# A change to a kernel

A Trainium2 kernel in raw Bass. Each change is traced through the code before it is run; then its result is given, and at the end why.

## The inputs

From the reference program:

~~~python
D_MODEL = 2048
BATCH = 1
SEQ = 256
DEPTH = 2
DEC_BATCH = 8
DEC_SEQ = 8
PAST_LEN = 256
PAGE_SIZE = 128
N_EVEN = (DEPTH + 1) // 2
N_ODD = DEPTH // 2
W_LRU = D_MODEL // 2
H_LRU = 16
BLK_LRU = W_LRU // H_LRU
CONV_LRU = 4
LRU_C = 8.0
H_ATT = 8
DV = (D_MODEL // 2) // H_ATT
DH = DV // 2
W_ATT = H_ATT * DV
W_IN_EVEN = 3 * W_ATT + 2 * W_LRU
W_OUT_EVEN = W_ATT + W_LRU
W_SC = D_MODEL
SC_CONV = 3
D_FF = 4 * D_MODEL
ROPE_THETA = 10000.0
RMS_EPS = 1e-6
Q_BLOCK = 128
NEG_INF = -1e30
kernel_name = "hybrid_rglru_diffattn_shortconv_decode_step"
~~~

The reference program's inputs, by name, type and shape:

~~~text
x_prompt: float32 [1, 256, 2048]
x_sample: float32 [8, 8, 2048]
cache_k: float32 [1, 20, 128, 8, 128]
cache_v: float32 [1, 20, 128, 8, 128]
state_lru_h: float32 [1, 8, 1024]
state_lru_conv: float32 [1, 8, 3, 1024]
state_sconv: float32 [1, 8, 2, 2048]
page_table: int32 [8, 2]
c_prompt: float32 [1, 2048]
c_sample: float32 [8, 2048]
norm_mix: float32 [2, 2048]
norm_mlp: float32 [2, 2048]
ada_mix_w: float32 [2, 2048, 6144]
ada_mix_b: float32 [2, 6144]
ada_mlp_w: float32 [2, 2048, 6144]
ada_mlp_b: float32 [2, 6144]
mlp_w1: float32 [2, 2048, 8192]
mlp_w2: float32 [2, 8192, 2048]
w_in_even: float32 [1, 2048, 5120]
w_out_even: float32 [1, 2048, 2048]
lru_conv_w: float32 [1, 4, 1024]
lru_conv_b: float32 [1, 1024]
lru_wa: float32 [1, 16, 64, 64]
lru_ba: float32 [1, 16, 64]
lru_wx: float32 [1, 16, 64, 64]
lru_bx: float32 [1, 16, 64]
lru_lam: float32 [1, 1024]
q_norm: float32 [1, 64]
k_norm: float32 [1, 64]
lambda_q1: float32 [1, 64]
lambda_k1: float32 [1, 64]
lambda_q2: float32 [1, 64]
lambda_k2: float32 [1, 64]
subln: float32 [1, 128]
w_in_odd: float32 [1, 2048, 6144]
sconv_w: float32 [1, 3, 2048]
w_out_odd: float32 [1, 2048, 2048]
~~~

## The kernel

This version passes the check below. Parts that the changes do not touch are left out, as marked.

~~~python
from contextlib import ExitStack, contextmanager
import numpy as np
import concourse.bass as bass
from concourse import mybir
F32 = mybir.dt.float32
F32R = mybir.dt.float32r
I32 = mybir.dt.int32
ALU = mybir.AluOpType
ACT = mybir.ActivationFunctionType
AX_X = mybir.AxisListType.X
P = 128
D = 2048
KT = D // P
# ... lines 14 to 16 left out
NC = 1 + NB
# ... lines 18 to 20 left out
FF = 8192
BLOCKS = FF // D
# ... lines 23 to 98 left out
    def up(self, n=1):
        self.off += n
        return self.now
@contextmanager
def looped(eng, lo, hi, per):
    if hi - lo == 1:
        yield lo
        return
    before = [(t, t.base, t.off) for t in per]
    with eng.Fori(lo, hi) as i:
        for t, base, off in before:
            t.base, t.off = base + i * per[t], off - lo * per[t]
        yield i
    for t, base, off in before:
        added = t.off - (off - lo * per[t])
        assert added == per[t], f"a turn adds {added}, not {per[t]}"
        t.base, t.off = base, off + (hi - lo) * per[t]
def trunk_kernel(nc, A, O):
    with ExitStack() as ctx:
# ... lines 118 to 130 left out
        TILE = 4 * T
# ... lines 132 to 135 left out
        RU = region(2 * KT * TILE)
        u_hi = at("u_hi", RU, [P, KT, T], F32R)
        u_lo = at("u_lo", RU + KT * TILE, [P, KT, T], F32R)
# ... lines 139 to 144 left out
        wide_later = at("wide_later", RW, [P, WIDE, D])
# ... lines 146 to 180 left out
        xtok = at("xtok", RH, [P, 3, D])
# ... lines 182 to 186 left out
        srow = at("srow", RH + 24576, [16, D])
        ytok = at("ytok", RH, [P, 3, D])
# ... lines 189 to 198 left out
        a_qn = at("a_qn", RH + 24576 + 7680, [P, 2, T])
        a_t1 = at("a_t1", RH + 24576 + 10240, [P, 2, T])
        a_t2 = at("a_t2", RH + 24576 + 12800, [P, 2, T])
        p_s = at("p_s", RM, [P, 2, 2, 384])
        p_t = at("p_t", RM + 6144, [P, 2, 384])
        s_kT = at("s_kT", RM, [P, H, PAST])
        s_q = at("s_q", RM + 8192, [P, H, 32])
        s_s = at("s_s", RM + 12800, [P, T])
        s_pt = at("s_pt", RH + 8192, [P, 3, H, 32])
        l_x2 = at("l_x2", RM, [P, 2, T])
        g_tmp = at("g_tmp", RM + 2 * TILE, [P, 2, T])
        l_a = at("l_a", RM + 4 * TILE, [P, 2, T])
        l_m = at("l_m", RM + 6 * TILE, [P, 2, T])
        l_d = at("l_d", RM + 8 * TILE, [P, 2, T])
        wgate = at("wgate", RU + 16 * TILE, [P, 2, LT, P])
        lrow = at("lrow", RM, [36, WL])
        l_g = at("l_g", RM + 4096, [P, 2, 2, T])
        l_b = at("l_b", RM + 10 * TILE, [P, 2, NB])
        srow_out = at("srow_out", RM, [18, D])
# ... lines 218 to 224 stand in the diff
            return wide_first[:, n] if n < FIRST - 2 else narrow[:, 2 * n - 2 * (FIRST - 2):2 * n - 2 * (FIRST - 2) + 2, :]
        narrow_row = narrow.rearrange("p k n -> p (k n)")
        def C(name, rows=P):
            return const[0:rows, COL[name][0]:COL[name][1]]
        def p_sum(r):
            return aux[:, 0, SEQ * r:SEQ * r + SEQ]
        def qk_tile(i):
            return 8 + i if i < 8 else i - 8
        def tok_bank(n):
            return (mm[:, 2, 0, :], aux[:, 0, :])[n % 2]
        def V(name, n=0):
            return vec[:, ROW[name] + n:ROW[name] + n + 1]
        names = set()
        def sems(text):
            out = [sem(n) for n in text.split()]
            assert not names & set(text.split())
            names.update(text.split())
            return out if len(out) > 1 else out[0]
        landed = [sem(f"landed{s}") for s in range(SLOTS)]
# ... lines 244 to 251 left out
        wide_used, narrow_used = sems("wide_used narrow_used")
# ... lines 253 to 255 left out
        vec_steps = sems("vec_steps")
# ... lines 257 to 261 left out
        ada_copied, fold_done, ada_turned, mod_ready = sems("ada_copied fold_done ada_turned mod_ready")
# ... lines 263 to 275 left out
        o_sq, o_ms, o_log, o_root, o_ready = sems("o_sq o_ms o_log o_root o_ready")
        gate_zero, gate_in = sems("gate_zero gate_in")
        l_conv, l_gates, l_tr, l_t, l_root, l_stage, l_rowT, l_row = sems("l_conv l_gates l_tr l_t l_root l_stage l_rowT l_row")
        g_poly, g_tanh = sems("g_poly g_tanh")
        y_val, y_hi = sems("y_val y_hi")
        c_copied = sem("c_copied")
        st_rowT, st_row = sems("st_rowT st_row")
        yt_t, y_even, y_odd = sems("yt_t y_even y_odd")
        stored = sems("stored")
        block = ctx.enter_context(nc.Block())
        def slab(W, row, col):
            def at_chunk(s):
                return W[row + 512 * s:row + 512 * (s + 1), bass.ds(col, COLS)].rearrange("(k p) n -> p k n", p=P)
            return at_chunk
        def ada_slab(W, k, col):
            return W[256 * k:256 * (k + 1), bass.ds(col, GCOLS)].rearrange("(k p) n -> p k n", p=P)
        def ada_burst(W, k, col):
            return W[P * k:P * (k + 4), bass.ds(col, GCOLS)].rearrange("(k p) n -> p k n", p=P)
        def ada_rows(W, row, part):
            return W[bass.ds(row, P), bass.ds(part * D, D)]
# ... lines 296 to 302 stand in the diff
        OPENING = [0, 4, 1, 5, 2, 6, 3, 7, 8, 9]
        BURSTS = [2, 2, 1, 1, 1, 1, 0, 0]
        @block.sync
        def _(sp):
            K, KW, KN = Tally(), Tally(), Tally()
            def load(src):
                slot = K.off % SLOTS
                if not (isinstance(K.now, int) and K.now < SLOTS):
                    sp.wait_ge(lo_ready, K.now - 3)
                sp.dma_start(raw[:, slot, :, :], src).then_inc(landed[slot], 16)
                K.up()
            def load_quad(src):
                for s in range(SLOTS):
                    load(src(s))
            def ada_first(n):
                slot = n % FIRST
                if n >= FIRST:
                    sp.wait_ge(first_used, n - (FIRST - 1))
                sp.dma_start(first_slot(n), ada_slab(ADA[0], n % 8, OPENING[n // 8] * GCOLS)
                             ).then_inc(first_in[slot], 16)
            def ada_wide(a, part):
                for n in range(KT):
                    slot = KW.now % WIDE
                    if KW.now >= WIDE:
                        sp.wait_ge(wide_used, KW.now - (WIDE - 1))
                    sp.dma_start(wide_later[:, slot], ada_rows(ADA[a], P * n, part)).then_inc(wide_in[slot], 16)
                    KW.up()
            def ada_narrow(a, g, tiles):
                if not (isinstance(KN.now, int) and KN.now == 0):
                    sp.wait_ge(narrow_used, KN.now)
                sp.dma_start(narrow[:, :, :], ada_burst(ADA[a], tiles[0], g * GCOLS)).then_inc(narrow_in, 16)
                KN.up()
            def turn_with_ada(src1, a, g, after):
                sources = [src1(s) for s in range(SLOTS)]
                if after is not None:
# ... lines 338 to 342 left out
            def turn_with_part(src1, a, part, row, after):
                sources = [src1(s) for s in range(SLOTS)]
                if after is not None:
                    sources += [after(s) for s in range(SLOTS)]
                for n in range(4):
                    sp.wait_ge(narrow_used, KN.now)
                    sp.dma_start(narrow_row, ada_rows(ADA[a], row + P * n, part)).then_inc(narrow_in, 16)
                    KN.up()
                    for src in sources[2 * n:2 * n + 2]:
                        load(src)
            def matrix(W, pairs, first=0):
                with looped(sp, first, pairs, {K: 4}) as j:
                    load_quad(slab(W, 0, j * COLS))
            W_IN = A["w_in_even"][0]
            def w_in_turns(first, last, a, part, after):
                with looped(sp, first, last, {K: 8, KN: 4}) as j:
                    turn_with_part(slab(W_IN, 0, j * (2 * COLS) + COLS), a, part, j * (4 * P) - first * (4 * P),
                                   slab(W_IN, 0, (j + 1) * (2 * COLS)))
                turn_with_part(slab(W_IN, 0, last * (2 * COLS) + COLS), a, part, (last - first) * (4 * P), after)
# ... lines 362 to 364 left out
                ada_first(n)
            load(opening[0])
            ada_first(15)
            for c in range(1, 4):
                load(opening[c])
            n = 16
            for c in range(32):
                for _ in range(2 * BURSTS[c % 8]):
                    ada_first(n)
                    n += 1
                load(opening[c + 4])
            sp.wait_ge(first_used, 80 - 80 % FIRST)
            turn_with_ada(slab(W_IN, 0, COLS), 0, 10, slab(W_IN, 0, 2 * COLS))
            turn_with_ada(slab(W_IN, 0, 3 * COLS), 0, 11, slab(W_IN, 0, 4 * COLS))
            w_in_turns(2, 5, 1, 0, None)
            halves = [slab(A["w_out_even"][0], 0, j * COLS) for j in range(2)]
            for s in (2, 3):
                load(halves[0](s))
            for s in (2, 3):
# ... lines 384 to 390 stand in the diff
                    load(half(s))
            matrix(A["w_out_even"][0], 8, 2)
            def mlp_weights(layer):
                return A["mlp_w1"][layer], A["mlp_w2"][layer].rearrange("(b s k p) n -> b s p k n", b=BLOCKS, s=SLOTS, p=P)
            def inward(W2, b, j):
                return lambda s: W2[bass.ds(b, 1), s, :, :, bass.ds(j * COLS, COLS)].rearrange("o p k n -> p (o k) n")
            def feed_forward(layer, b):
                W1, W2 = mlp_weights(layer)
                with looped(sp, 0, KT // 2, {K: 4}) as j:
                    load_quad(slab(W1, 0, b * D + j * COLS))
                with looped(sp, 0, KT // 2, {K: 4}) as j:
                    load_quad(inward(W2, b, j))
            def feed_with_ada(b, a, part, after):
                W1, W2 = mlp_weights(0)
                with looped(sp, 0, 3, {K: 8, KN: 4}) as j:
                    turn_with_part(slab(W1, 0, b * D + j * (2 * COLS) + COLS), a, part, j * (4 * P),
# ... lines 407 to 421 stand in the diff
                    load_quad(slab(A["w_in_odd"][0], 0, end + (part * D - COLS)))
            matrix(A["w_out_odd"][0], 8)
            with looped(sp, 0, BLOCKS, {K: 64}) as b:
                feed_forward(1, b)
        @block.gpsimd
        def _(pool):
            stores = [0]
            def store(dst, src):
                pool.dma_start(dst, src).then_inc(stored, 16)
                stores[0] += 1
            pool.dma_start(ptab[:, :], A["page_table"].rearrange("(o a) c -> o (a c)", o=1)).then_inc(tab_in, 16)
            pool.wait_ge(first_used, 80)
            pool.memset(wgate[:, :, :, :], 0.0).then_inc(gate_zero, 1)
            pool.wait_ge(gate_zero, 1)
            for n, w in enumerate((A["lru_wa"], A["lru_wx"])):
                for half in range(2):
                    pool.dma_start(wgate[64 * half:64 * half + 64, n, :, 64 * half:64 * half + 64],
                                   w[0].rearrange("(t a) i j -> a i t j", a=2)[half]).then_inc(gate_in, 16)
            for n, (kp, ks, tok) in enumerate(((O["v_p"], O["v_s"], vtok), (O["k_p"], O["k_s"], ktok))):
# ... lines 441 to 482 left out
        def _(act):
            K, G, U, AG, AF, AN = Tally(), Tally(), Tally(), Tally(), Tally(), Tally()
            N = [0]
            fn = nc.scalar.activation
            def split(n=4):
                for _ in range(n):
                    slot = K.off % SLOTS
                    act.wait_ge(landed[slot], (K.now - slot) * 4 + 16)
                    if not (isinstance(K.now, int) and K.now < SLOTS):
                        act.wait_ge(chunk_used, K.now - 3)
                    fn(w_hi[:, slot], raw[:, slot], ACT.Copy).then_inc(hi_ready, 1)
                    K.up()
            def multiplied(ahead=4):
                act.wait_ge(chunk_used, K.now - ahead)
            def ada_out(opening=False):
                if opening:
                    act.wait_ge(first_used, AF.up(8))
                else:
                    act.wait_ge(narrow_used, AN.up(4))
                if not (isinstance(AG.now, int) and AG.now == 0):
                    act.wait_ge(fold_done, AG.now)
                fn(ares[:, :], acc, ACT.Copy).then_inc(ada_copied, 1)
                AG.up()
# ... lines 506 to 509 left out
            for n in range(2):
                half = slice(D // 2 * n, D // 2 * n + D // 2)
# ... lines 512 to 570 left out
            def root():
                act.wait_ge(sq_summed, N[0] + 1)
                fn(rstd[:, :], aux[:, 0, 0:T], ACT.Ln, scale=1.0 / D, bias=C("eps")).then_inc(norm_log, 1)
# ... lines 574 to 602 left out
            def rounds(n):
                with looped(act, 0, n, {K: 4}):
                    split()
            def mlp(last):
                def hidden(r, j, ahead=4):
# ... lines 608 to 610 left out
                    fn(u_hi[:, bass.ds(j, 2), :], mtmp[:, r], ACT.Copy).then_inc(u_hi_ready, 1)
                    U.up()
                def block_(ahead):
                    with looped(act, 0, 4, {K: 8, U: 2}) as i:
                        split()
                        hidden(0, i * 4)
                        split()
                        hidden(1, i * 4 + 2)
                    rounds(7 + ahead)
                with looped(act, 0, BLOCKS - last, {K: 64, U: 8}):
                    block_(1)
                if last:
                    block_(0)
# ... lines 624 to 725 left out
            fn(small[:, 1, 12:16], small[:, 1, 12:16], ACT.Exp, scale=-0.5).then_inc(s_root, 1)
            def mixed(n):
                first = 4 * n if n < 2 else 16 + 4 * n
                fn(h_hi[:, 4 * n:4 * n + 4, :], pj[:, first:first + 4, :], ACT.Copy).then_inc(y_hi, 1)
            def squared(i):
                if i >= 2:
                    act.wait_ge(o_ms, i - 1)
                fn(l_g[:, 0, i % 2, 0:SEQ], pj[:, i, 0:SEQ], ACT.Square).then_inc(o_sq, 1)
            def rooted(i):
                act.wait_ge(o_ms, i + 1)
                if i >= 2:
                    act.wait_ge(o_ready, i - 1)
                fn(l_g[:, 1, i % 2, 0:SEQ], (mm[:, 2, 1], aux[:, 0])[i % 2][:, 0:SEQ], ACT.Ln, scale=1.0 / DV,
                   bias=C("eps")).then_inc(o_log, 1)
                act.wait_ge(o_log, i + 1)
                fn(l_g[:, 1, i % 2, 0:SEQ], l_g[:, 1, i % 2, 0:SEQ], ACT.Exp, scale=-0.5).then_inc(o_root, 1)
            act.wait_ge(stored, 64)
            act.wait_ge(y_val, 4)
            mixed(2)
# ... lines 745 to 751 stand in the diff
            for i in range(1, H):
                if i + 1 < H:
                    squared(i + 1)
                rooted(i)
                if i in (2, 4):
                    split(1)
                if i == 4:
                    act.wait_ge(s_out, 1)
                    act.wait_ge(o_ready, 4)
                    mixed(0)
            split(2)
            act.wait_ge(o_ready, H)
            mixed(1)
            split(2)
            rounds(1)
            act.wait_ge(l_rowT, 1)
            fn(lrow[:, 0:512], mm[0:36, 2, 0, :], ACT.Copy)
            fn(lrow[:, 512:1024], aux[0:36, 0, :], ACT.Copy).then_inc(l_row, 1)
            rounds(6)
# ... lines 771 to 775 left out
            G.off = 44 + 8 + 32
            with looped(act, 0, KT // 2, {K: 12, G: 3}) as j:
# ... lines 778 to 781 left out
                G.up(3)
                act.wait_ge(pair_free, G.now + 2)
                fn(u_hi[:, bass.ds(j * 2, 2), :], mtmp[:, 1], ACT.Copy).then_inc(u_hi_ready, 1)
# ... lines 785 to 801 left out
        def _(dve):
            K, G, U, steps = Tally(), Tally(), Tally(), Tally()
            G.off = 2
# ... lines 805 to 811 left out
            def split(n=4):
                for _ in range(n):
                    slot = K.off % SLOTS
                    dve.wait_ge(hi_ready, K.now + 1)
                    v.tensor_tensor(w_lo[:, slot], raw[:, slot], w_hi[:, slot].bitcast(F32), ALU.subtract
                                    ).then_inc(lo_ready, 1)
                    K.up()
# ... lines 819 to 853 left out
            AG, AT, X, R, SQ = Tally(), Tally(), Tally(), Tally(), Tally()
            X.off = 1
            def ada_bias(a, g):
                AG.up()
                dve.wait_ge(fold_done, AG.now)
                bias = vec[:, bass.ds(g * 4 + ADA_B[a], 4)].unsqueeze(2).broadcast_to([P, 4, NC])
                v.tensor_tensor(mod[:, a, bass.ds(g * 4, 4), :], folded.rearrange("p (t c) -> p t c", c=NC), bias,
                                ALU.add).then_inc(mod_ready, 1)
            def ada_part(a, part, bank, *done):
                dve.wait_ge(*done)
                dve.wait_ge(mod_ready, AG.now)
                AG.up()
                AT.up()
                v.transpose(ares[:, :], bank).then_inc(ada_turned, 1)
                dve.wait_ge(ada_turned, AT.now)
                bias = vec[:, bass.ds(part * KT + ADA_B[a], KT)].unsqueeze(2).broadcast_to([P, KT, NC])
                v.scalar_tensor_tensor(mod[:, a, bass.ds(part * KT, KT), :],
                                       ares.rearrange("p (t c) -> p t c", c=32)[:, :, 0:NC], 0.5, bias, ALU.mult, ALU.add
                                       ).then_inc(mod_ready, 1)
# ... lines 873 to 900 left out
            def norm_block(b):
                dve.wait_ge(mod_ready, 2 * b + 2)
# ... lines 903 to 1000 left out
            def gathered(p, c):
# ... lines 1002 to 1015 left out
                G.up()
# ... lines 1017 to 1035 left out
            def residual(r, j, n, ahead=4, squares=False):
                multiplied(ahead)
                dve.wait_ge(x_ready, X.now)
                gate = mod[:, n, bass.ds(j + 2 * KT, 2), 1:NC]
                step(v.tensor_tensor(gated_s[:, :, :].rearrange("p t (b q) -> p t b q", b=NB),
                                     mm[:, r, :, SEQ:T].rearrange("p t (b q) -> p t b q", b=NB),
                                     gate.unsqueeze(3).broadcast_to([P, 2, NB, DS]), ALU.mult))
                for m in range(2):
                    x = xT[:, bass.ds(j + m, 1), 0:SEQ].rearrange("p o t -> p (o t)")
                    g = mod[:, n, bass.ds(j + m + 2 * KT, 1), 0:1].rearrange("p o c -> p (o c)")
                    ins = v.scalar_tensor_tensor(x, mm[:, r, m, 0:SEQ], g, x, ALU.mult, ALU.add)
                ins.then_inc(pair_free, 1)
                settle()
                x = xT[:, bass.ds(j, 2), SEQ:T]
                v.tensor_tensor(x, x, gated_s[:, :, :], ALU.add).then_inc(x_ready, 1)
                G.up()
                X.up()
                if squares:
                    square(j, squares == "last")
            def last_pairs(n):
                split()
                residual(0, 12, n, squares=True)
                split(3)
                dve.wait_ge(mod_ready, MOD_READY[N[0]])
                amplitude()
                residual(1, 14, n, ahead=3, squares="last")
            def outward(n, squares=True, mid=None):
                per = {K: 8, G: 2, X: 2, steps: 2}
                if squares:
# ... lines 1065 to 1077 stand in the diff
                    residual(1, i * 4 + 2, n, squares=squares)
                if squares:
                    last_pairs(n)
            def turn_with_extra(out0, out1, extra=(), mid=None, late=None):
                for n in range(4):
                    split(1)
                    if n < len(extra):
                        extra[n]()
                out0()
                if mid is not None:
                    mid()
                split(3)
                if late is not None:
                    late()
                split(1)
                out1()
                for f in extra[4:]:
                    f()
            def mlp(n, last, parts=False):
                def hidden(r, j):
                    R.up()
                    dve.wait_ge(relu_out, R.now)
                    v.tensor_tensor(mtmp[:, r], mtmp[:, r], mtmp[:, r], ALU.mult).then_inc(u_val, 1)
                    U.up()
                    dve.wait_ge(u_hi_ready, U.now)
                    v.tensor_tensor(u_lo[:, bass.ds(j, 2), :], mtmp[:, r], u_hi[:, bass.ds(j, 2), :].bitcast(F32),
                                    ALU.subtract).then_inc(u_ready, 1)
                def block_(ahead, part=None, squares=False, gate=False):
                    with looped(dve, 0, 4, {K: 8, R: 2, U: 2}) as i:
                        split()
                        hidden(0, i * 4)
                        split()
                        hidden(1, i * 4 + 2)
# ... lines 1111 to 1119 stand in the diff
                            residual(0, i * 4, n)
                            split()
                            residual(1, i * 4 + 2, n)
# ... lines 1123 to 1135 stand in the diff
                    if last:
                        block_(0)
            NU = Tally()
            def project(r, j, ahead=4):
                multiplied(ahead)
                v.tensor_copy(pj[:, bass.ds(j, 2), :], mm[:, r, :, 0:T]).then_inc(pair_free, 1)
                G.up()
            def conv_and_gelu(i):
                gate = pj[:, bass.ds(i * 2 + 24, 2), :]
                def conv(k):
                    settle()
                    for m in range(2):
                        w = vec[:, bass.ds(i * 2 + (ROW["lru_conv_w"] + k * LT + m), 1)]
                        x_p = xl_p[:, bass.ds(i * 2 + m, 1), k:k + SEQ].rearrange("p o t -> p (o t)")
                        x_s = xl_s[:, bass.ds(i * 2 + m, 1), :, k:k + DS].rearrange("p o b q -> p (o b) q")
                        t_p, t_s = l_x2[:, m, 0:SEQ], l_x2[:, m, SEQ:T].rearrange("p (b q) -> p b q", b=NB)
                        if k == 0:
                            bias = vec[:, bass.ds(i * 2 + (ROW["lru_conv_b"] + m), 1)]
                            v.tensor_scalar(t_p, x_p, w, bias, ALU.mult, ALU.add)
# ... lines 1155 to 1162 left out
                def gelu(n):
                    if n == 0:
                        step(v.tensor_tensor(g_tmp[:, :, :], gate, gate, ALU.mult))
                    elif n == 1:
                        step(v.tensor_scalar(g_tmp[:, :, :], g_tmp[:, :, :], 0.044715, 1.0, ALU.mult, ALU.add))
                    elif n == 2:
                        v.tensor_tensor(g_tmp[:, :, :], g_tmp[:, :, :], gate, ALU.mult).then_inc(g_poly, 1)
                    else:
                        dve.wait_ge(g_tanh, i + 1)
                        step(v.scalar_tensor_tensor(gate, g_tmp[:, :, :], 1.0, gate, ALU.add, ALU.mult))
# ... lines 1173 to 1205 left out
            dve.wait_ge(pair_free, G.now)
# ... lines 1207 to 1215 left out
            ada_part(1, 0, acc, narrow_used, 24)
            project(1, 22, 0)
            dve.wait_ge(pair_free, G.now)
# ... lines 1219 to 1263 left out
            for h in range(H + 1):
                if h < H:
                    p_scores(h)
                if h == 0:
                    ada_part(1, 1, acc, wide_used, KT)
# ... lines 1269 to 1273 left out
            step(v.memset(s_pt[:, :, :, :], 0.0))
            settle()
            def s_keys(b):
                dve.wait_ge(s_kTt, 2 * b + 2)
                if b:
                    dve.wait_ge(s_score, b)
                v.tensor_copy(s_kT[:, 4:8, :], mm[:, 1, :, :].rearrange("p a (h k) -> p (a h) k", h=2))
                for n in range(2):
                    half = slice(DH * n, DH * n + DH)
                    for a in range(2):
                        at_col = 16 * a + 8 * n
                        ins = v.tensor_copy(s_q[half, a:H:2, at_col:at_col + DS],
                                            pj[half, a:H:2, SEQ + DS * b:SEQ + DS * b + DS])
                ins.then_inc(s_prep, 1)
            s_keys(0)
            for b in range(NB):
                dve.wait_ge(s_score, b + 1)
                step(v.tensor_scalar(s_s[:, 0:PAST], mm[:, 2, 0, 0:PAST], SCALE, None, ALU.mult))
                c0 = COL["mask_s"][0] + TS * b
                step(v.scalar_tensor_tensor(s_s[:, PAST:T], mm[:, 2, 0, PAST:T], SCALE, const[:, c0:c0 + TS],
# ... lines 1294 to 1301 stand in the diff
                step(v.tensor_tensor(small[:, 0, 11:12], small[:, 0, 10:11], lam[:, 1:2], ALU.mult))
                settle()
                v.tensor_scalar(s_s[:, :], s_s[:, :], small[:, 0, 11:12], None, ALU.mult).then_inc(s_w, 1)
                if b + 1 < NB:
                    s_keys(b + 1)
                dve.wait_ge(s_wT, b + 1)
                now, before = 8 * (b % 4), 8 * ((b - 1) % 4)
                if b:
                    dve.wait_ge(s_o, b)
                    v.memset(s_pt[:, :, :, before:before + 8], 0.0)
# ... lines 1312 to 1318 stand in the diff
                            small[:, 1, 12:16].unsqueeze(2).broadcast_to([P, 4, P]), ALU.mult).then_inc(s_norm, 1)
            def low(n, turn):
                first = 4 * n if n < 2 else 16 + 4 * n
                dve.wait_ge(y_hi, turn)
                v.tensor_tensor(h_lo[:, 4 * n:4 * n + 4, :], pj[:, first:first + 4, :],
                                h_hi[:, 4 * n:4 * n + 4, :].bitcast(F32), ALU.subtract).then_inc(h_ready, 1)
            def scaled_head(i):
                dve.wait_ge(o_root, i + 1)
                v.scalar_tensor_tensor(pj[:, i, 0:SEQ], pj[:, i, 0:SEQ], subln[:, 0:1], l_g[:, 1, i % 2, 0:SEQ],
                                       ALU.mult, ALU.mult).then_inc(o_ready, 1)
            low(2, 1)
            low(3, 2)
            split(1)
            scaled_head(0)
            split(1)
            dve.wait_ge(s_back, 1)
            for n in range(4):
                rows, cols = slice(4 * (n % 2), 4 * (n % 2) + 4), slice(SEQ + 32 * (n // 2), SEQ + 32 * (n // 2) + 32)
                ins = v.tensor_scalar(pj[:, rows, cols], mm[:, 2, 0, P * n:P * n + P].rearrange("p (j t) -> p j t", j=4),
                                      subln[:, 0:1], None, ALU.mult)
# ... lines 1339 to 1350 left out
            residual(0, 0, 0, ahead=2, squares=True)
            split()
            residual(1, 2, 0, squares=True)
            with looped(dve, 1, 3, {K: 8, G: 2, X: 2, SQ: 2, steps: 4}) as i:
                split()
                residual(0, i * 4, 0, squares=True)
                split()
                residual(1, i * 4 + 2, 0, squares=True)
# ... lines 1359 to 1364 left out
            with looped(dve, 0, KT // 2, {K: 12, G: 3, U: 1, steps: 5, Z: 1}) as j:
# ... lines 1366 to 1371 left out
                G.up(2)
                v.tensor_tensor(c_s[:, :, :, 2:2 + DS], mm[:, 1, :, SEQ:T].rearrange("p t (b q) -> p t b q", b=NB),
                                mtmp[:, 0, :, SEQ:T].rearrange("p t (b q) -> p t b q", b=NB), ALU.mult).then_inc(pair_free, 2)
                dve.wait_ge(pair_free, G.now)
# ... lines 1376 to 1396 left out
                G.up()
# ... lines 1398 to 1400 left out
                v.tensor_tensor(u_lo[:, bass.ds(j * 2, 2), :], mtmp[:, 1], u_hi[:, bass.ds(j * 2, 2), :].bitcast(F32),
                                ALU.subtract).then_inc(u_ready, 1)
            outward(2)
# ... lines 1404 to 1411 left out
        def _(pe):
            K, G, R, F, KF, KW, KN = Tally(), Tally(), Tally(), Tally(), Tally(), Tally(), Tally()
# ... lines 1414 to 1416 left out
            def pair(r, hi, lo, inputs=None, free=None, count=G, before=None, between=None):
                pe.wait_ge(*(free or (pair_free, G.now + 1)))
                for s in range(SLOTS):
                    slot = K.off % SLOTS
                    if before is not None:
                        before(s)
                    pe.wait_ge(lo_ready, K.now + 1)
                    for kk in range(4):
                        k = 4 * s + kk
                        if inputs is not None:
# ... lines 1427 to 1434 left out
                    if between is not None:
                        between(s)
                count.up()
            def pairs(n, hi, lo, inputs=None):
                if inputs is not None:
# ... lines 1440 to 1442 left out
                if n:
                    with looped(pe, 0, n // 2, {K: 8, G: 2}):
                        pair(0, hi, lo)
                        pair(1, hi, lo)
            def ada_tile_in(k, w):
                strip = slice(32 * (k % 4), 32 * (k % 4) + 32)
                return mul(acc[strip, :], cs[:, k, :], w, k < 4, k >= KT - 4)
# ... lines 1450 to 1464 left out
            def ada_wide():
                slot, k = KW.now % WIDE, KW.now % KT
                if k == 0:
                    pe.wait_ge(ada_turned, KW.now // KT + 1)
                pe.wait_ge(wide_in[slot], 16 * (KW.now // WIDE + 1))
                part_tile(acc, k, wide_later[:, slot]).then_inc(wide_used, 1)
                KW.up()
            def ada_part(bank, k):
                pe.wait_ge(narrow_in, KN.now * 16 + 16)
                part_tile(bank, k, narrow_row).then_inc(narrow_used, 1)
                KN.up()
            def ada_narrow(tiles):
                if tiles[0] == 0 and not (isinstance(F.now, int) and F.now == 0):
                    pe.wait_ge(ada_copied, F.now)
                pe.wait_ge(narrow_in, KN.now * 16 + 16)
                for k in tiles:
                    ins = ada_tile_in(k, narrow[:, k % NARROW, :])
                ins.then_inc(narrow_used, 1)
                KN.up()
            def fold():
                if not (isinstance(F.now, int) and F.now == 0):
                    pe.wait_ge(mod_ready, F.now)
# ... lines 1487 to 1491 left out
            def turn_with_part(hi, lo, bank, first, inputs=None, free=(None, None), count=G, after=None):
                def burst(first):
                    return lambda s: ada_part(bank, first + s // 2) if s % 2 == 0 else None
                pair(0, hi, lo, inputs, free[0], count, before=burst(first))
                pair(1, hi, lo, None, free[1]() if free[1] else None, count, before=burst(first + 2), between=after)
            def turn_with_ada(hi, lo, inputs=None, free=(None, None), count=G, after=None):
# ... lines 1498 to 1577 left out
            def quarter(p, c):
                slot = K.now % SLOTS
                pe.wait_ge(pair_free, G.now + 1)
# ... lines 1581 to 1594 left out
                G.up()
# ... lines 1596 to 1615 left out
            for i in range(4):
# ... lines 1617 to 1623 left out
                else:
                    if i == 2:
                        pe.wait_ge(ada_copied, F.now)
                    turn_with_part(h_hi, h_lo, acc, 4 * (i - 2), after=after)
            turn_with_part(h_hi, h_lo, acc, 8)
            turn_with_part(h_hi, h_lo, acc, 12)
            pe.wait_ge(l_tr, LT)
            pe.wait_ge(pair_free, 46)
            for i in range(17):
# ... lines 1633 to 1643 left out
                    tile = 16 + n if n < 8 else n
                    for tt in range(3):
                        rows = P if tt < 2 else TS
                        ins = turn(tok_bank(n)[0:rows, P * tt:P * tt + P], pj[:, tile, P * tt:P * tt + rows])
                    ins.then_inc(tok_t, 1)
                if i < 16:
                    ada_wide()
                if i >= 1:
                    pe.wait_ge(qk_norm, i)
                    mul(mm[:, 0, (i - 1) % 2, 0:T], C("rot"), a_qn[:, (i - 1) % 2], True, True).then_inc(qk_rot, 1)
            pe.wait_ge(qk_ready, 16)
            pe.wait_ge(tok_ready, 16)
            def p_scores(h):
                if h >= 2:
                    pe.wait_ge(p_max, h - 1)
                for n in range(2):
                    half = slice(DH * n, DH * n + DH)
                    mul(mm[:, h % 2, n, 0:P], pj[half, h, 0:P], pj[half, 8 + h, 0:P], True, True)
                    ins = mul(mm[:, h % 2, n, P:384], pj[half, h, P:SEQ], pj[half, 8 + h, 0:SEQ], True, True)
# ... lines 1663 to 1676 stand in the diff
                cols, out = slice(P * h, P * h + P), p_sum(r)
                mul(out[:, 0:P], vtok[:, 0, cols], p_t[:, r, 0:P], True, True)
                mul(out[:, P:SEQ], vtok[:, 0, cols], p_t[:, r, P:2 * P], True, False)
                mul(out[:, P:SEQ], vtok[:, 1, cols], p_t[:, r, 2 * P:384], False, True).then_inc(p_o, 1)
            p_scores(0)
            p_scores(1)
            for h in range(H):
                if h + 2 < H:
                    p_scores(h + 2)
                p_values(h)
            pe.wait_ge(p_out, H)
            def s_keys(b):
                page = (kpage, kpage2)[b % 2]
                pe.wait_ge(keys_in[b % 2], 32 * (b // 2 + 1))
                for a in range(2):
                    if b:
                        pe.wait_ge((s_kTe, s_prep)[a], b)
                    for h in range(4 * a, 4 * a + 4):
                        for g in range(PAGES):
# ... lines 1696 to 1700 left out
            for b in range(NB):
# ... lines 1702 to 1717 left out
                ada_wide()
# ... lines 1719 to 1723 left out
                ada_wide()
# ... lines 1725 to 1749 left out
            pe.wait_ge(pair_free, G.now + 2)
            half_pair(0, 2)
            head_sums(2)
            half_pair(0, 3)
            head_sums(3)
            half_pair(1, 2)
            head_sums(4, 5)
            half_pair(1, 3)
            head_sums(6, 7)
            for r in range(2):
                half_pair(r, 0)
                half_pair(r, 1)
                G.up()
            pe.wait_ge(l_stage, 1)
            for j in range(LT):
                bank = (mm[0:36, 2, 0, :], aux[0:36, 0, :])[j // 4]
                ins = turn(bank[:, P * (j % 4):P * (j % 4) + P], lstage[:, j, :])
            ins.then_inc(l_rowT, 1)
            pairs(6, h_hi, h_lo)
            def u_block():
                base, off = UB.base, UB.off
                UB.up(8)
# ... lines 1772 to 1778 stand in the diff
                        turn_with_part(h_hi, h_lo, acc, 4 * i, None,
                                       ((relu_out, R.now - 1), lambda: (relu_out, R.now - 1)), R)
# ... lines 1781 to 1787 stand in the diff
                with looped(pe, 0, BLOCKS, {K: 64, G: 8, R: 8, UB: 8}):
                    pair(0, h_hi, h_lo, h_inputs(count), (pair_free, G.now + 1), R)
                    pair(1, h_hi, h_lo, None, (pair_free, G.now + 2), R)
                    with looped(pe, 1, 4, {K: 8, R: 2}):
                        for r in range(2):
                            pair(r, h_hi, h_lo, None, (relu_out, R.now - 1), R)
                    u_inputs = u_block()
                    pair(0, u_hi, u_lo, u_inputs, (relu_out, R.now - 1))
                    pair(1, u_hi, u_lo, None, (relu_out, R.now))
                    with looped(pe, 1, 4, {K: 8, G: 2}):
                        for r in range(2):
                            pair(r, u_hi, u_lo)
            UB = Tally()
            pe.wait_ge(l_row, 1)
            norm()
            mlp_with_parts(10)
            norm()
            def three(inputs=None):
                for r in range(3):
                    pair(r, h_hi, h_lo, inputs if r == 0 else None, (pair_free, G.now))
            three(h_inputs(16))
            with looped(pe, 1, KT // 2, {K: 12, G: 3}):
                three()
            pair(0, u_hi, u_lo, lambda s, kk: pe.wait_ge(u_ready, 32 + 2 * s + 2) if kk == 0 else None)
# ... lines 1812 to 1815 left out
            pair(1, u_hi, u_lo)
            with looped(pe, 1, 4, {K: 8, G: 2}):
                pair(0, u_hi, u_lo)
                pair(1, u_hi, u_lo)
# ... lines 1820 to 1839 left out
OUTS = [("y_p", (SEQ, D), (1, SEQ, D)), ("y_s", (TS, D), (NB, DS, D)),
# ... lines 1841 to 1844 left out
        ("sc_p", (2, D), (1, 1, 2, D)), ("sc_s", (2 * NB, D), (1, NB, 2, D))]
# ... lines 1846 to 1857 left out
~~~

## The check

Each version is built for the chip and then run in the instruction-level simulator with its race detector on. The run must end, and the outputs must be finite and agree with the reference within bounds. A version can fail by a data race, a semaphore race, a deadlock, NaN or inf, wrong values, a read of memory that it has not written, or a refusal by the build. The simulator fills memory that was never written with NaN and refuses most reads of bytes that still belong to an earlier tile.

## Change 1, to the kernel above

~~~diff
--- before.py
+++ after.py
@@ -218,7 +218,7 @@
         mm = ctx.enter_context(nc.psum_tensor("mm", [P, 3, 2, 512], F32))
         aux = ctx.enter_context(nc.psum_tensor("aux", [P, 2, 512], F32))
         acc = aux[:, 1, :]
-        acc_gate = mm[:, 2, 1, :]
+        acc_gate, acc_last = mm[:, 2, 1, :], mm[:, 2, 0, :]
         folded = mm[:, 2, 1, 448:448 + 4 * NC]
         def first_slot(n):
             n %= FIRST
@@ -296,7 +296,7 @@
         ADA = [A["ada_mix_w"][0], A["ada_mlp_w"][0], A["ada_mix_w"][1], A["ada_mlp_w"][1]]
         ADA_B = [ROW["ada_mix_b"], ROW["ada_mlp_b"], ROW["ada_mix_b"] + 48, ROW["ada_mlp_b"] + 48]
         GAIN = [ROW["norm_mix"], ROW["norm_mlp"], ROW["norm_mix"] + KT, ROW["norm_mlp"] + KT]
-        MOD_READY = [8, 15, 21, 21]
+        MOD_READY = [8, 14, 21, 21]
         H_READY = [0, 10, 16, 22]
         UNITS = [(0, 1), (1, 1), (2, 2), (4, 4), (8, 4), (12, 4)]
         X_READY = [1, 9, 41, 49, 81]
@@ -384,7 +384,6 @@
                 load(halves[1](s))
             sp.wait_ge(chunk_used, 80)
             ada_wide(1, 1)
-            ada_wide(1, 2)
             ada_wide(2, 0)
             for half in halves:
                 for s in (0, 1):
@@ -407,15 +406,16 @@
                                    slab(W1, 0, b * D + (j + 1) * (2 * COLS)))
                 turn_with_part(slab(W1, 0, b * D + 7 * COLS), a, part, 12 * P, inward(W2, b, 0))
                 turn_with_part(inward(W2, b, 1), 2, 2, b * (4 * P), inward(W2, b, 2))
-                with looped(sp, 3, KT // 2, {K: 4}) as j:
+                turn_with_part(inward(W2, b, 3), 3, 2, b * (4 * P), inward(W2, b, 4))
+                with looped(sp, 5, KT // 2, {K: 4}) as j:
                     load_quad(inward(W2, b, j))
                 if after is not None:
                     load_quad(slab(W1, 0, after))
             load_quad(slab(A["mlp_w1"][0], 0, 0))
-            feed_with_ada(0, 2, 1, D)
-            with looped(sp, 1, BLOCKS - 1, {K: 64, KN: 20}) as b:
-                feed_with_ada(b, 3, b - 1, (b + 1) * D)
-            feed_with_ada(3, 3, 2, None)
+            feed_with_ada(0, 1, 2, D)
+            feed_with_ada(1, 2, 1, 2 * D)
+            feed_with_ada(2, 3, 0, 3 * D)
+            feed_with_ada(3, 3, 1, None)
             with looped(sp, 1, KT // 2 + 1, {K: 12}) as j:
                 end = sp.snap(j * COLS)
                 for part in (1, 2, 0):
@@ -745,7 +745,7 @@
             squared(0)
             mixed(3)
             squared(1)
-            act.wait_ge(wide_used, KT * 3)
+            act.wait_ge(wide_used, KT * 2)
             split(1)
             rooted(0)
             split(1)
@@ -1065,13 +1065,14 @@
                     step(v.memset(sq_sum[:, :, :], 0.0))
                     settle()
                     per |= {SQ: 2, steps: 4}
+                with looped(dve, 0, 2, per) as i:
+                    split()
+                    residual(0, i * 4, n, squares=squares)
+                    split()
+                    residual(1, i * 4 + 2, n, squares=squares)
                 if mid is not None:
-                    split()
-                    residual(0, 0, n, squares=squares)
-                    split()
-                    residual(1, 2, n, squares=squares)
                     mid()
-                with looped(dve, 0 if mid is None else 1, 3 if squares else 4, per) as i:
+                with looped(dve, 2, 3 if squares else 4, per) as i:
                     split()
                     residual(0, i * 4, n, squares=squares)
                     split()
@@ -1111,9 +1112,10 @@
                     if part is not None:
                         NU.up(16)
                         ada_part(*part, acc, narrow_used, NU.now)
-                        NU.up(4)
+                        NU.up(8)
+                        dve.wait_ge(mod_ready, AG.now)
                     if ahead:
-                        outward(n, squares, (lambda: ada_part(2, 2, acc_gate, narrow_used, NU.now)) if gate else None)
+                        outward(n, squares, last_parts if gate else None)
                     else:
                         with looped(dve, 0, 3, {K: 8, G: 2, X: 2, steps: 2}) as i:
                             split()
@@ -1123,13 +1125,16 @@
                         split()
                         residual(0, 12, n)
                         residual(1, 14, n, ahead=0)
+                def last_parts():
+                    ada_part(2, 2, acc_gate, narrow_used, NU.now - 4)
+                    ada_part(3, 2, acc_last, narrow_used, NU.now)
                 per = {G: 8, R: 8, U: 8, X: 8, steps: 8}
                 if parts:
                     NU.up(24)
+                    block_(1, (1, 2))
                     block_(1, (2, 1))
-                    with looped(dve, 1, BLOCKS - 1, {K: 64, AG: 1, AT: 1, NU: 20, **per}) as b:
-                        block_(1, (3, b - 1))
-                    block_(1, (3, 2), squares=True, gate=True)
+                    block_(1, (3, 0))
+                    block_(1, (3, 1), squares=True, gate=True)
                 else:
                     with looped(dve, 0, BLOCKS - last, {K: 64, **per}):
                         block_(1)
@@ -1294,8 +1299,6 @@
                                             ALU.mult, ALU.add))
                 settle()
                 v.tensor_reduce(small[:, 0, 8:9], s_s[:, :], AX_X, ALU.max, negate=True).then_inc(s_max, 1)
-                if b == 0:
-                    ada_part(1, 2, acc, wide_used, 2 * KT)
                 dve.wait_ge(s_exp, b + 1)
                 step(v.reciprocal(small[:, 0, 10:11], small[:, 0, 9:10]))
                 settle()
@@ -1312,7 +1315,7 @@
                 v.tensor_copy(s_pt[:, 0:2, :, now:now + 8], mm[:, 2, 0, 0:P].rearrange("p (a h q) -> p a h q", a=2, h=H))
                 v.tensor_copy(s_pt[0:TS, 2, :, now:now + 8], mm[0:TS, 2, 0, P:P + 64].rearrange("p (h q) -> p h q", h=H)
                               ).then_inc(s_pte, 1)
-            ada_part(2, 0, acc, wide_used, 3 * KT)
+            ada_part(2, 0, acc, wide_used, 2 * KT)
             dve.wait_ge(s_root, 1)
             v.tensor_tensor(s_kT[:, 2:4, :].rearrange("p a (n d) -> p (a n) d", n=2),
                             aux[:, 0, :].rearrange("p (n d) -> p n d", n=4),
@@ -1663,14 +1666,12 @@
                 ins.then_inc(p_score, 1)
             def p_values(h):
                 r = h % 2
-                ada_wide()
                 pe.wait_ge(p_w, h + 1)
                 if h >= 2:
                     pe.wait_ge(p_pt, h - 1)
                 for k in range(3):
                     ins = turn(mm[:, 2, r, P * k:P * k + P], p_s[:, r, 0, P * k:P * k + P])
                 ins.then_inc(p_wT, 1)
-                ada_wide()
                 pe.wait_ge(p_pt, h + 1)
                 if h >= 1:
                     pe.wait_ge(p_out, h)
@@ -1772,7 +1773,7 @@
                 return lambda s, kk: pe.wait_ge(u_ready, base + (off + 2 * s + 2)) if kk == 0 else None
             def mlp_with_parts(count):
                 for b in range(BLOCKS):
-                    pe.wait_ge(ada_turned, b + 4)
+                    pe.wait_ge(ada_turned, b + 3)
                     turn_with_part(h_hi, h_lo, acc, 0, h_inputs(count),
                                    ((pair_free, G.now + 1), lambda: (pair_free, G.now + 2)), R)
                     for i in range(1, 4):
@@ -1781,7 +1782,8 @@
                     relu = R.now
                     turn_with_part(u_hi, u_lo, acc_gate, 4 * b, u_block(),
                                    ((relu_out, relu - 1), lambda: (relu_out, relu)))
-                    with looped(pe, 1, 4, {K: 8, G: 2}):
+                    turn_with_part(u_hi, u_lo, acc_last, 4 * b, None, (None, None))
+                    with looped(pe, 2, 4, {K: 8, G: 2}):
                         for r in range(2):
                             pair(r, u_hi, u_lo)
             def mlp(count):
~~~

### Trace

1. Hunks in order.
- `acc_last = mm[:, 2, 0, :]`, a new PSUM accumulator name.
- `MOD_READY[1]` goes from 15 to 14.
- SP drops `ada_wide(1, 2)`.
- SP adds a part turn over `inward(W2, b, 3)`, and its four feed calls are now Python calls.
- ACT waits `wide_used` for `KT * 2`.
- `outward` is split into trips 0..1, `mid`, and trips from 2.
- DVE `block_` advances NU by 16+8, gains a `mod_ready` wait, and uses `last_parts`.
- The s phase loses `ada_part(1, 2)`; the (2, 0) wait becomes `2 * KT`.
- PE `p_values` loses two `ada_wide()` calls.
- PE waits `ada_turned` for b+3, and adds a turn into `acc_last`, with its pair loop starting at 2.

2. Wide tiles. SP now issues (1,1) and (2,0), 16 each, 32 in all. PE calls `ada_wide()` for i = 0..15 in the qk loop, then twice per b over `range(NB)`. NB is 8 (DEC_BATCH), giving 16 more. Total is 32. Tile 0 waits `ada_turned` 1, which is (1,0). Tile 16 waits 2, supplied by `ada_part(1, 1)` at h == 0 on DVE with `wide_used` 16. DVE reaches that without needing tile 16, so no cycle forms. `ada_part(2, 0)` waits 32, which is the last tile, and ACT waits the same 32.

3. Does an early prefetch of (2,0) damage a tile? Each wide DMA waits `wide_used` for `KW.now - (WIDE - 1)`, the release of the previous user of its slot, and PE waits `wide_in[slot]` for its round. The ring protocol is unchanged; only fewer tiles travel through it.

4. Do the removed PE calls carry waits that others need? They held `wide_in` and `ada_turned` waits only. The turns into `mm[:, 2, r]` keep `p_w` and `p_pt`; for h < 2 the `tok_ready` 16 wait precedes them. The removed DVE call sat between `s_max` and the `s_exp` wait, and nothing there reads `ares`.

5. Turn counts: (1,0)=1, (1,1)=2, (2,0)=3, then blocks (1,2)=4, (2,1)=5, (3,0)=6, (3,1)=7. PE needs acc free for block b after turn b+3: b=0 waits 3, b=1 waits 4, b=3 waits 6. Each is the previous turn out of acc, so the value is exact.

6. `mod_ready` counts. Twelve bias groups give 12; (1,0) 13, (1,1) 14, (2,0) 15; the blocks give 16, 17, 18, 19; (2,2) 20, (3,2) 21. The mlp norm needs shift and scale of index 1, parts 0 and 1, both within 14. The next norm waits 21 in `last_pairs`, after `mid` in block 3, so 21 has been issued by the same queue. All twelve parts of the four modulations exist: 10+2 groups for a=0, parts 0,1,2 for a=1, 2 and 3.

7. When is the gate of index 1 first read? `residual` with n=1 reads `mod[:, 1, 2*KT..]` in block 0's `outward`. `ada_part(1, 2)` runs just before it, and the new `dve.wait_ge(mod_ready, AG.now)` waits for 16. The Trainium skill warns that DVE queue order does not make a same-engine read-after-write safe; this wait supplies the order.

8. Narrow counts. Before the MLP: two ada turns give 8, the w_in turns 3×4 + 4 = 16, total 24, matching `NU.up(24)`. Per block PE uses 16 + 4 + 4 = 24.
- Block 0: DVE waits 40, then NU becomes 48.
- Block 1: waits 64, then 72.
- Block 3: waits 112, then 120. `last_parts` waits 116 for acc_gate and 120 for acc_last, in PE's order.

The closure is defined after `block_` but before any call, so the name resolves. The second part waits `mod_ready` 20 before overwriting `ares`.

9. SP order inside a block. Chunk quads after `inward(0)` are 1,2 in the first part turn, 3,4 in the second, then 5,6,7. PE uses 0,1 in the gate turn, 2,3 in the new turn, and 4..7 in the loop 2..3. SP sends part rows `b * 4P + P * n` of ADA[3], PE uses tiles 4b..4b+3: equal. Can the single narrow buffer lock? SP's first new tile waits for the fourth gate tile, used by PE in pair 1 at s=2. That pair needs inward 1, all issued by SP earlier. PE's pair on inward 2 needs new tiles 0 and 1; tile 1 comes after the first two chunks of inward 3, whose slots depend on splitting inward 2's first chunks. ACT and DVE do that ahead of the pair: same stagger as the gate turn.

10. Is `mm[:, 2, 0]` free throughout the MLP? Its last earlier reader shown is ACT's `fn(lrow[:, 0:512], mm[0:36, 2, 0, :])`; `l_row` is signalled by the following ACT copy and PE waits `l_row` 1 before the MLP. MLP pairs use `mm[:, 0]` and `mm[:, 1]`, norm sums use aux bank 0. The Trainium skill makes clearing a matter of one 2 KiB bank and the written quadrants, so acc_last's strips, started at k = 0 in block 0 and continued to k = 15 in block 3, are disturbed by no other bank. The next user, `three()` with r=2, writes after norm and `pair_free` increments that follow both transposes on DVE. The fp32 PSUM transpose is the same operand form as acc_gate.

11. Loop arithmetic in `outward`. With squares: trips 0,1, then 2 unrolled, then pairs at 12 and 14. Without: 0,1, then 2,3. Each trip adds G 2, X 2 and steps 2 or 4, as `per` declares; `looped` with hi - lo == 1 yields the integer 2 and tallies advance directly. At `mid` DVE has completed pairs 0..3, and acc_last's last tile belongs to pair 3, so the 120 wait cannot block PE.

12. PE's new turn has `(None, None)`: pair 0 waits `pair_free` G+1, pair 1 likewise since `free[1]` is None. Its count is G, two ups, followed by two trips of G 2: with the first turn, 8 per block. DVE consumes 8 as well. The per-block SP chunk total is 64.

13. Some reader waits stand in left-out lines, such as Pool's region handoffs, and cannot be checked. The riskiest new access is acc_last in `mm[:, 2, 0]` across four blocks; `pe.wait_ge(l_row, 1)` and `ada_part(3, 2, acc_last, narrow_used, NU.now)` close it. Every count traced agrees, so the forecast is a clean run.

Verdict before the run: it passes the check (chance of passing: 88 in 100).

### Result

The version passed the check. It also gave the right result on a Trainium2 chip.

## Why change 1 passed

A near version failed with a data race:

~~~text
RaceCondition: Single-core race (core 0)
READ(mod_62) without proper synchronization with prior op WRITE(mod_62) which is DVE instruction #802, but this READ is only synchronized with DVE instructions through #801.
Prior Instruction I-5317 : DVE TensorScalarPtr wait:S[ada_turned]>=4 out=[dt.float32@mod_62_set+720:[[1728, 128], [1, 144]]] in=[dt.float32@ares_84_set:[[512, 128], [32, 16], [1, 9]], 0.5, dt.float32@vec_61_set+192:[[371, 128], [1, 16], [0, 9]]] op0=AluOpType.mult reverse0=False op1=AluOpType.add reverse1=False apply_transpose=False is_tensor_scalar_addr=False is_scalar_tensor_tensor=True is_tensor_tensor_scan=False negate_second_output=False  update:S[mod_ready]++1
[cut]
~~~

From that version to this one:

~~~diff
--- before.py
+++ after.py
@@ -1114,4 +1114,5 @@
                         ada_part(*part, acc, narrow_used, NU.now)
                         NU.up(8)
+                        dve.wait_ge(mod_ready, AG.now)
                     if ahead:
                         outward(n, squares, last_parts if gate else None)
~~~

The easiest place to break was the gate of index 1. Its transposed part used to be made in the s phase. It is now made inside `block_`, just before `outward(n, squares, ...)`, whose `residual` reads `mod[:, n, bass.ds(j + 2 * KT, 2), 1:NC]` on DVE.

The added `dve.wait_ge(mod_ready, AG.now)` orders that read. `ada_part` itself waits only for the count before its own increment: 15, then it raises AG to 16. The message fits. Its write starts at 720 = 432 + 288, which is index 1, part 2 of `mod`, with `wait:S[ada_turned]>=4`. The two versions differ only in that wait. The reader's line is cut; likely it is the gate read in `residual(0, ...)` of the first block.

The deciding rule is in the message and a skill page: queue order on DVE does not order a write before a later read, so a wait or an explicit drain must. The same page reports that one intervening DVE op removed the stale read in its measurement, and `split()` stands between here, so harm on a chip from the near version is uncertain and not run.

The other new risk, `acc_last`, is held by `pe.wait_ge(l_row, 1)` and by the `narrow_used` wait for 120; the wait for 116 guards `acc_gate`.

The trace in hindsight. The forecast was right. Step 7 decided it: it named the first reader of the moved gate, the added wait and its value, 16, and the near run confirms that this line was needed. The recount agrees: 32 wide tiles, `ada_turned` b+3, `mod_ready` 14 before the MLP and 21 at its end, `narrow_used` 24 before the MLP and 24 per block, 8 pairs outward. Step 2 rests partly on left-out lines around the `ada_wide()` calls in `for b in range(NB)`. Step 13 left Pool's handoffs open, and the passing run settles that doubt for the simulator. The correct result on the chip supports the `acc_last` accumulation of step 10.

To carry over. When a produced value is moved next to its first reader on the same Vector queue, check for a wait that includes the producer's own increment, since a helper's internal wait may cover only the increment before it.
